# Two-layer modulated sequence backbone with convolution, recurrence, Fourier, spatial-gating and MLP blocks

A Trainium2 kernel in Tile, and a series of changes to it. Each change is traced through the code, then its result is given.

The kernel runs two layers over six 128-token tiles; each layer has a mixing phase, driven by the letters of `STEPS`, and an MLP phase. Working buffers come from `Heap`, which hands out columns of one SBUF arena, and `placed` gives each place an F32 tensor and an F32R tensor over the same bytes. Weights are listed as `Unit` objects, loaded ahead by `pump`, and, unless marked raw, split into a rounded high part and a remainder; `mm` then issues three F32R products per block into PSUM, where `mm` tiles have three slots and `aux` tiles two. ScalarE and VectorE evacuate the results; they and GpSimd normalise and gate them. Tile places the semaphores, while manual edges in `_emit` fix the order of the products and those in `behind` the order of activation-table users.

## The inputs

The reference program's inputs, by name, type and shape:

~~~text
x: float32 [1, 512, 1024]
c: float32 [1, 1024]
ctx: float32 [1, 256, 1024]
c_ctx: float32 [1024]
w_mod: float32 [2, 1024, 6144]
b_mod: float32 [2, 6144]
w_in: float32 [2, 1024, 1792]
conv_w: float32 [2, 4, 512]
conv_b: float32 [2, 512]
lru_wa: float32 [2, 2, 8, 64, 64]
lru_ba: float32 [2, 2, 512]
lru_wx: float32 [2, 2, 8, 64, 64]
lru_bx: float32 [2, 2, 512]
lru_lam: float32 [2, 2, 512]
sg_ws: float32 [2, 4, 128, 128]
sg_b: float32 [2, 4, 128]
fourier_w: float32 [2, 4, 64, 64]
g_mix: float32 [2, 1024]
w_out: float32 [2, 1024, 1024]
ln1_g: float32 [2, 1024]
ln1_b: float32 [2, 1024]
w_up: float32 [2, 1024, 5632]
w_down: float32 [2, 2816, 1024]
ln2_g: float32 [2, 1024]
ln2_b: float32 [2, 1024]
~~~

## The kernel

This version passes the check below. Parts that the changes do not touch are left out, as marked.

~~~python
import math
from contextlib import ExitStack
import numpy as np
import concourse.bass as bass
import concourse.tile as tile
from concourse import mybir
from concourse._compat import with_exitstack
F32 = mybir.dt.float32
F32R = mybir.dt.float32r
AF = mybir.ActivationFunctionType
ALU = mybir.AluOpType
AX = mybir.AxisListType
P = 128
D = 1024
SEQ = 512
CTX = 256
DEPTH = 2
KC = D // P
NC_T = CTX // P
NL_T = SEQ // P
NT = NC_T + NL_T
TOK = CTX + SEQ
D_A = 512
MA = D_A // P
D_IN = 1792
D_FF = 2816
NFF = D_FF // P
N_MOD = 6
GRID_W = 64
HEAD = 64
EPS = 1e-6
ALPHA = (2 * DEPTH) ** 0.25
EPS_X = EPS * ALPHA * ALPHA
ARENA = 51200
GRAN = 128
AGE = 30
LRU_LAG = 20
LOAD_AGE = 30
FF_GROUPS = ((0, 4), (4, 8), (8, 12), (12, 17), (17, 22))
OUT_ORDER = (0, 1, 2, 3, 4, 5, 6, 7)
MIX_MODS = ((4, 5, 6, 8, 7, 9), ())
BETWEEN = 2
START_RESERVE = 11000
MIX_RESERVE = (12000, 9000)
STEPS = ("feaekZeeppzssz6ssgpgpsssVvvsvUuuumgmcLccw7RmtgmmDm", "faeekeeZpsspszzcsppVcssvsvgULuDsugwgtg")
PARAMS_AT = 5
NEXT_AT = {6: 0, 7: 2, 9: 1, 10: 3, 12: 6, 13: 7, 15: 8, 16: 9, 18: 4, 19: 5}
class Heap:
    def __init__(self, n):
        self.n = n // GRAN
        self.used = [False] * self.n
        self.freed = [-1000.0] * self.n
        self.clock = 0.0
    def alloc(self, cols, must=True, age=AGE):
        need = -(-cols // GRAN)
        best = None
        i = 0
        while i < self.n:
# ... lines 59 to 61 left out
            j = i
            while j < self.n and not self.used[j]:
                j += 1
            if j - i >= need:
                for s in {i, j - need}:
                    recent = max(0, age - (self.clock - max(self.freed[s : s + need])))
                    waste = 0 if j - i == need else (4 if j - i > 4096 // GRAN else 8)
                    key = (recent + waste, s)
                    if best is None or key < best[0]:
                        best = (key, s)
            i = j
        if best is None:
            if must:
                gaps = "".join("." if not u else "#" for u in self.used[::2])
                raise RuntimeError(f"arena full: {cols} columns wanted, {self.free_cols()} free {gaps}")
            return None
        s = best[1]
        for i in range(s, s + need):
            self.used[i] = True
        return (s * GRAN, need)
    def free(self, slot, lag):
        s, need = slot[0] // GRAN, slot[1]
        for i in range(s, s + need):
            assert self.used[i]
            self.used[i] = False
            self.freed[i] = self.clock + lag
    def free_cols(self):
        return GRAN * (self.n - sum(self.used))
class Buf:
    def __init__(self, k, cols, must=True, age=AGE):
        self.k = k
        self.cols = cols
        self.slot = k.heap.alloc(cols, must, age)
    def ap(self, dt=F32):
        return self.k.placed(self.slot[0], self.cols, dt)
    @property
    def f(self):
        return self.ap()
    @property
    def r(self):
        return self.ap(F32R)
    def free(self, lag=0):
        self.k.heap.free(self.slot, lag)
        self.slot = None
class TensorEngine:
    def __init__(self, tc, heap):
        self.tc, self.heap, self.fixed, self.prev = tc, heap, False, None
    def _emit(self, f, *args, **kw):
        i = f(*args, **kw)
        if self.fixed and self.prev is not None:
            self.tc.add_manual_dep(
                i.ins, self.prev.ins.name, mybir.DependencyInfo(mybir.DependencyClass.NoSync, mybir.DependencyReason.DATA), reason="order of the products"
            )
        self.prev = i
        return i
    def matmul(self, out, lhsT, rhs, **kw):
        n = math.prod(rhs.shape[1:]) * (1 if rhs.dtype == F32R else 4) / 2400
        self.heap.clock += n / 4 if "tile_position" in kw else n
        return self._emit(self.tc.nc.tensor.matmul, out, lhsT, rhs, **kw)
    def transpose(self, *args, **kw):
        self.heap.clock += 0.1
        return self._emit(self.tc.nc.tensor.transpose, *args, **kw)
class Unit:
    def __init__(self, name, cols, load, scale=None, zero=False, raw=False):
        self.name, self.cols, self.load, self.scale, self.zero, self.raw = name, cols, load, scale, zero, raw
        self.low = self.high = None
        self.is_split = False
class Kernel:
    def __init__(self, ctx, tc, t):
        self.tc, self.nc, self.t = tc, tc.nc, t
        self.cp = ctx.enter_context(tc.tile_pool(name="consts", bufs=1))
        self.ps = ctx.enter_context(tc.tile_pool(name="psum", bufs=1, space=bass.MemoryType.PSUM))
        self.heap = Heap(ARENA)
        self.pe = TensorEngine(tc, self.heap)
        self.places = {}
        self.small_n = 0
    def placed(self, col, cols, dt):
        key = (col, cols, dt)
        if key not in self.places:
            name = f"{'f' if dt == F32 else 'r'}_{col}_{cols}"
            self.places[key] = self.nc.alloc_sbuf_tensor_at(name, [P, cols], dt, offset=self.t["arena"] + 4 * col)
        return self.places[key][:, :]
    def buf(self, cols):
        return Buf(self, cols)
    def psum_big(self):
        return self.ps.tile([P, 1024], F32, tag="mm", name="mm", bufs=3)
    def psum_aux(self):
        return self.ps.tile([P, 512], F32, tag="aux", name="aux", bufs=2)
    def small(self, cols):
        n = self.small_n % 24
        self.small_n += 1
        return self.smalls[:, n * 24 : n * 24 + cols]
    def mm(self, out, lh, rh, first, last):
        nc = self.nc
        (lH, lL), (rH, rL) = lh, rh
        self.pe.matmul(out, lH, rH, start=first, stop=False)
        self.pe.matmul(out, lH, rL, start=False, stop=False)
        self.pe.matmul(out, lL, rH, start=False, stop=last)
    def tt(self, eng, out, a, b, op):
        return eng.tensor_tensor(out=out, in0=a, in1=b, op=op)
    def split(self, h, low, src, eng="act", sub=None):
        if eng == "act":
            i = self.nc.scalar.activation(h, src, AF.Copy)
        else:
            i = self.nc.vector.tensor_copy(h, src)
        self.tt(sub or self.nc.vector, low, src, h.bitcast(F32), ALU.subtract)
        return i
    def behind(self, insts, firsts):
        for i in insts:
            for f in firsts:
                self.tc.add_manual_dep(
                    i.ins, f.ins.name, mybir.DependencyInfo(mybir.DependencyClass.NoSync, mybir.DependencyReason.DATA), reason="activation tables"
                )
    def in_turn(self, insts):
        self.behind(insts, self.turn)
        self.turn = insts
    def rstd(self, out, var, scale, eps):
        n = var.shape[-1]
        v = self.small(n)
        self.nc.vector.tensor_scalar(out=v, in0=var, scalar1=scale, scalar2=eps, op0=ALU.mult, op1=ALU.add)
        self.nc.gpsimd.tensor_tensor(out=out, in0=v, in1=self.neghalf[:, 0:n], op=ALU.pow)
    def pump(self, reserve):
        while self.next_load < len(self.units):
            u = self.units[self.next_load]
            if self.next_load - self.next_use >= self.depth:
                break
            owed = sum(v.cols for v in self.units[self.next_use : self.next_load] if not (v.raw or v.is_split))
            if self.heap.free_cols() < reserve + u.cols + self.owe * owed:
                break
            b = Buf(self, u.cols, must=False, age=LOAD_AGE) if u.cols else None
            if b is not None and b.slot is None:
                break
            self._load(u, b)
    def _load(self, u, b):
        u.low = b
        if u.zero:
            self.nc.gpsimd.memset(b.f, 0.0)
        u.load(b.f if b is not None else None)
        self.next_load += 1
    def _split(self, u, must=True):
        if u.is_split or u.raw or u.low is None:
            return
        b = Buf(self, u.cols, must)
        if b.slot is None:
            return
        u.is_split = True
        u.high = b
        if u.scale is None:
            self.split(u.high.r, u.low.r, u.low.f, self.weng, self.wsub)
        else:
            u.scale(u)
    def use(self, name):
        i = self.next_use
        u = self.units[i]
        assert u.name == name, (u.name, name)
        while self.next_load <= i:
            v = self.units[self.next_load]
            self._load(v, Buf(self, v.cols) if v.cols else None)
        self._split(u)
        self.next_use += 1
        for j in range(i + 1, min(i + 1 + self.ahead, self.next_load)):
            v = self.units[j]
            if self.heap.free_cols() >= v.cols + self.reserve:
                self._split(v, False)
        self.pump(self.reserve)
        return u
    def use_all(self, names):
        return [self.use(n) for n in names]
    def drop(self, u):
        u.low.free()
        if u.high is not None:
            u.high.free()
    def consts(self):
        nc, t, cp = self.nc, self.t, self.cp
        self.cst = cp.tile([P, 3 * P], F32, tag="cst", name="cst")
# ... lines 237 to 239 left out
        self.neghalf = cp.tile([P, 8], F32, tag="neghalf", name="neghalf")
        nc.vector.memset(self.neghalf, -0.5)
        self.ones = cp.tile([P, P], F32, tag="ones", name="ones")
        nc.vector.memset(self.ones, 1.0)
        self.smalls = cp.tile([P, 24 * 24], F32, tag="smalls", name="smalls")
        self.sel = cp.tile([P, 2, P], F32R, tag="sel", name="sel")
        self.onesr = cp.tile([P, P], F32R, tag="onesr", name="onesr")
        self.Xb = [self.buf(D) for _ in range(NT)]
        self.X = [b.f for b in self.Xb]
        self.XTb = [[self.buf(n * D) for n in (NC_T, NL_T)] for _ in range(2)]
        self.XTv = [[b.r.rearrange("p (t k n) -> p t k n", k=KC, n=P) for b in bs] for bs in self.XTb]
        self.stc = cp.tile([P, KC, 32], F32, tag="stc", name="stc")
        self.modT = cp.tile([P, 4, KC, 2], F32, tag="modT", name="modT")
        self.par = cp.tile([P, P], F32, tag="par", name="par")
        self.spl = cp.tile([P, 2, 8], F32, tag="spl", name="spl")
    def XT(self, a, b):
        s, o = (0, 0) if b <= NC_T else (1, NC_T)
        assert a >= o
        return tuple(v[s][:, a - o : b - o] for v in self.XTv)
    def lhs_tok(self, t_i, k):
        return tuple(x[:, 0, k, :] for x in self.XT(t_i, t_i + 1))
    def rhs_tok(self, a, b, k):
        return tuple(x[:, :, k, :] for x in self.XT(a, b))
# ... lines 263 to 276 left out
    def selectors(self):
        nc, t = self.nc, self.t
        sl = self.buf(2 * P)
        nc.sync.dma_start(out=sl.f, in_=t["k_sel"])
        nc.vector.tensor_copy(self.sel.rearrange("p s n -> p (s n)"), sl.f)
        nc.vector.tensor_copy(self.onesr, self.ones)
        sl.free()
    def load_tokens(self):
        nc, t = self.nc, self.t
        for i in range(NC_T):
            nc.sync.dma_start(out=self.X[i], in_=t["ctx"][0, i * P : (i + 1) * P, :])
        nc.gpsimd.dma_start(out=self.posr.f[0:8, :], in_=t["k_posr"])
        nc.gpsimd.dma_start(out=self.pos.f[:, 0:512], in_=t["k_posc"])
        for i in range(NL_T):
            nc.sync.dma_start(out=self.X[NC_T + i], in_=t["x"][0, i * P : (i + 1) * P, :])
    def first_tokens(self):
# ... lines 293 to 317 left out
        return part
    def first_cols(self, ti, st):
        nc = self.nc
        if ti % 2 == 0:
# ... lines 322 to 330 left out
    def first_mod(self, ks):
        nc = self.nc
        for k in ks:
            for s, a, b in ((1, 0, NC_T), (0, NC_T, NT)):
# ... lines 335 to 338 left out
                H, L = (x[:, :, k, :] for x in self.XT(a, b))
                nc.scalar.activation(H, y, AF.Copy)
                self.tt(nc.vector if s == 0 else nc.gpsimd, L, y, H.bitcast(F32), ALU.subtract)
    def first_proj(self, u, ps, ks):
        w = tuple(b.r.rearrange("p (k n) -> p k n", n=P) for b in (u.high, u.low))
        for k in ks:
            for a, b in ((0, NC_T), (NC_T, NT)):
                self.mm(ps[:, 256 + a * P : 256 + b * P], tuple(x[:, k, :] for x in w), self.rhs_tok(a, b, k), k == 0, k == KC - 1)
# ... lines 347 to 354 left out
        def first(m):
            us.append(self.use(f"in0.a{m}"))
            ps.append(self.psum_big())
            self.first_proj(us[m], ps[m], ka)
# ... lines 359 to 372 left out
    def params(self, l):
        self.params_cols(l)
        self.softplus()
    def params_cols(self, l):
        nc = self.nc
        u = self.use(f"par{l}")
        rows = u.low.f
        ps = self.psum_aux()
        self.pe.transpose(ps[:, 0:104], rows[0:104, :], self.ident[0:104, 0:104])
        nc.vector.tensor_copy(self.par[:, 0:104], ps[:, 0:104])
        self.drop(u)
# ... lines 384 to 401 left out
    def mlp_mods(self, l):
        at = {1: [(l, 10)], 2: [(l, 11)]}
        if l == 0:
            at.update({f: [(1, blk)] for f, blk in NEXT_AT.items()})
        halves = {}
        for f, mods in at.items():
            for m, blk in mods:
                for i in range(2):
                    halves.setdefault(f + i, []).append((m, blk, i))
        return halves
# ... lines 412 to 424 left out
    def mod_part(self, l, blk):
        ps = self.mod_block(l, blk)
        b = self.buf(512)
        self.nc.scalar.activation(b.f, ps, AF.Copy)
        return b
# ... lines 430 to 457 left out
    def mod_streams(self, m, blk):
        return 2 if m == 0 or blk < 4 else 1
# ... lines 460 to 500 left out
    def bcast_row(self, out, src):
        self.nc.sync.dma_start(out=out, in_=src.partition_broadcast(P))
    def gate_rows(self, l, j, ctx_too):
        bs = [self.buf(D) for _ in range(2 if ctx_too else 1)]
        for b in bs:
            self.bcast_row(b.f, self.t["b_mod"][l][j * D : (j + 1) * D])
        return bs, [b.f for b in bs]
    def ln_stats(self, x, eps, scale=None):
        nc = self.nc
        st = self.small(12).rearrange("p (c s) -> p c s", s=6)
        for c in range(2):
            nc.vector.bn_stats(out=st[:, c, :], in_=x[:, c * 512 : (c + 1) * 512])
        return self.ln_end(st, eps, scale)
    def ln_end(self, st, eps, scale=None):
        nc = self.nc
        mv = self.small(4)
# ... lines 517 to 523 left out
    def normal(self, x, stats=None):
        nc = self.nc
        mu, r = stats or self.ln_stats(x, EPS_X)
        n = self.buf(D)
        nm = self.small(4)[:, 0:1]
        nc.vector.scalar_tensor_tensor(out=nm, in0=mu, scalar=-1.0, in1=r, op0=ALU.mult, op1=ALU.mult)
        nc.scalar.activation(n.f, x, AF.Identity, bias=nm, scale=r)
        return n
    def modulate(self, ti, n, slot, eng):
        nc = self.nc
        s = 1 if ti < NC_T else 0
        for g in range(2):
# ... lines 536 to 547 left out
            H, L = (x[:, 0].rearrange("p k n -> p (k n)")[:, c] for x in self.XT(ti, ti + 1))
# ... lines 549 to 551 left out
        n.free()
    def post_ln(self, ti, st, g, b, last):
        nc = self.nc
        x = self.X[ti]
# ... lines 556 to 563 left out
    def ends(self, tiles, project, m, rows, slot, fill, cuts, done):
# ... lines 565 to 568 left out
        def run(n):
            for _ in range(min(n, len(fill))):
                fill.pop(0)()
        def mod(i):
            if 0 <= i and not last:
                ti = tiles[i]
                self.modulate(ti, ns.pop(ti), slot, nc.vector if i > len(tiles) - 3 else nc.gpsimd)
# ... lines 576 to 593 left out
        run(len(fill))
    def parts(self, names, chunks, early):
        us, ps = self.use_all(names[:early]), []
        def piece(j, i):
            if j == len(us):
                us.append(self.use(names[j]))
            if i == 0:
                ps.append(self.psum_big())
            a, b = chunks[i]
            w = tuple(x.r.rearrange("p (k n) -> p k n", n=P) for x in (us[j].high, us[j].low))
            for k in range(KC):
                self.mm(ps[j][:, 256 + a * P : 256 + b * P], tuple(x[:, k, :] for x in w), self.rhs_tok(a, b, k), k == 0, k == KC - 1)
            if i == len(chunks) - 1:
                self.drop(us[j])
        order = [(j, i) for i in range(len(chunks)) for j in range(early)]
        n = len(order) - early
        order = order[:n] + [(j, i) for i in range(len(chunks) - 1) for j in range(early, len(names))] + order[n:]
        order += [(j, len(chunks) - 1) for j in range(early, len(names))]
        return [lambda j=j, i=i: piece(j, i) for j, i in order], ps
    def ln_rows(self, l, which, last):
        bs = [self.buf(D), self.buf(D)]
        g, bb = (b.f for b in bs)
        self.bcast_row(g, self.t[f"ln{which}_g"][l])
        self.bcast_row(bb, self.t[f"ln{which}_b"][l])
        if not last:
            self.nc.gpsimd.tensor_scalar(out=bb, in0=bb, scalar1=ALPHA, scalar2=0.0, op0=ALU.mult, op1=ALU.add)
        return bs, g, bb
    def chan_proj(self, u, lo):
        ps = self.psum_big()
        w = tuple(b.r.rearrange("p (k n) -> p k n", n=P) for b in (u.high, u.low))
        for a, b in ((0, NC_T), (NC_T, NT)):
            if a * P >= lo:
                o = ps[:, 256 + a * P : 256 + b * P]
                for k in range(KC):
                    self.mm(o, tuple(x[:, k, :] for x in w), self.rhs_tok(a, b, k), k == 0, k == KC - 1)
        return ps
# ... lines 630 to 641 left out
    def conv_split(self, cv):
        xh, xl = self.buf(TOK), self.buf(TOK)
        self.split(xh.r, xl.r, cv[0].f)
        cv += [xh, xl]
# ... lines 646 to 707 left out
    def rms(self, y):
        nc = self.nc
        j = self.buf(256)
        ss = self.small(4)
        nc.scalar.activation(j.f, y, AF.Square, accum_out=ss[:, 0:1])
        j.free()
        self.rstd(ss[:, 1:2], ss[:, 0:1], 1.0 / 256, EPS)
        nc.vector.tensor_scalar(out=y, in0=y, scalar1=ss[:, 1:2], scalar2=None, op0=ALU.mult)
    def put_group(self, y, ti, k):
        n = y.shape[-1] // P
        ps = self.psum_aux()
        for q in range(n):
            self.pe.transpose(ps[:, q * P : (q + 1) * P], y[:, q * P : (q + 1) * P], self.ident)
        H, L = (x[:, :, k : k + 2, :] for x in self.XT(ti, ti + n // 2))
        src = ps[:, 0 : n * P].rearrange("p (t k n) -> p t k n", k=2, n=P)
        self.nc.scalar.activation(H, src, AF.Copy)
        self.nc.vector.tensor_tensor(out=L, in0=src, in1=H.bitcast(F32), op=ALU.subtract)
    def split_psum(self, h, low, src):
        self.nc.scalar.activation(h, src, AF.Copy)
        self.nc.vector.tensor_tensor(out=low, in0=src, in1=h.bitcast(F32), op=ALU.subtract)
# ... lines 728 to 738 left out
    def gating_maps(self, l):
        u = self.use(f"sg{l}")
        ws = [self.buf(512), self.buf(512)]
        ps = self.psum_aux()
        for h in range(4):
            self.pe.transpose(ps[:, h * P : (h + 1) * P], u.low.f[:, h * P : (h + 1) * P], self.ident)
        self.split_psum(ws[0].r, ws[1].r, ps)
        self.drop(u)
        return ws
    def fourier_in(self, u, lo):
        pz = self.chan_proj(u, lo)
        self.drop(u)
        zt = (self.buf(TOK), self.buf(TOK))
        self.split_psum(zt[0].r[:, lo:], zt[1].r[:, lo:], pz[:, 256 + lo : 1024])
        return zt
    def fourier_cols(self, tiles, bd, zt):
        bdv = tuple(b.r.rearrange("p (k n) -> p k n", n=256) for b in bd)
        zc = [(self.buf(512), self.buf(512)) for _ in tiles]
        for n, ti in enumerate(tiles):
            ps = self.psum_aux()
            o = ps.rearrange("p (c k e) -> p k c e", c=2, k=2)
            for k in range(2):
                self.mm(o[:, k], tuple(b.r[:, ti * P : (ti + 1) * P] for b in zt[k]), tuple(x[:, k, :].rearrange("p (c e) -> p c e", c=2) for x in bdv), True, True)
            self.split_psum(*(b.r for b in zc[n]), ps)
        return zc
    def fourier(self, l, tiles, zc, between):
        ctx_too = tiles[0] == 0
        zcv = [tuple(b.r.rearrange("p (c n) -> p c n", c=2) for b in pair) for pair in zc]
        late = []
        def positions(mat, base, cnt):
            for m in range(cnt):
                if base + m == BETWEEN:
                    between()
                ps = self.psum_aux()
                for c in range(2):
                    for j in range(cnt):
                        self.mm(
                            ps[:, 0:256], mat(c, j, m), tuple(x[:, c, :] for x in zcv[base + j]),
                            c == 0 and j == 0, c == 1 and j == cnt - 1,
                        )
                y = self.buf(256)
                self.nc.scalar.activation(y.f, ps[:, 0:256], AF.Copy)
                self.rms(y.f)
                late.append((y, tiles[base + m]))
                if len(late) > 1:
                    put()
            for pair in zc[base : base + cnt]:
                for b in pair:
                    b.free()
        def put():
            y, ti = late.pop(0)
            self.put_group(y.f, ti, 6)
            y.free()
        if ctx_too:
            uc = self.use("dftc")
            positions(lambda c, j, m: tuple(b.r[:, c * 512 + j * 256 + m * P : c * 512 + j * 256 + (m + 1) * P] for b in (uc.high, uc.low)), 0, NC_T)
            self.drop(uc)
        us = self.use_all([f"{nm}{l}.{q}" for nm in ("k_cosl", "k_sinl") for q in range(2)])
        def mat(c, j, m):
            u = us[2 * c + j // 2]
            o = (j % 2) * 512 + m * P
            return (u.high.r[:, o : o + P], u.low.r[:, o : o + P])
        positions(mat, NC_T if ctx_too else 0, NL_T)
        for u in us:
            self.drop(u)
        return put
    def gelu(self, out, ps, then=None):
        nc = self.nc
        def rest(src):
            self.behind([nc.scalar.activation(out, src, AF.Gelu)], self.turn)
            if then is not None:
                then()
        if self.hold:
            nc.scalar.activation(out, ps, AF.Copy)
            self.late.append(lambda: rest(out))
        else:
            rest(ps)
    def gating_in(self, tiles, half, pair, w, then=None):
        z = self.buf(512)
        ps = self.psum_aux()
        for n in range(2):
            for k in range(KC):
                o = ps[:, n * 256 : (n + 1) * 256]
                self.mm(o, self.lhs_tok(tiles[2 * pair + n], k), tuple(x[:, k % 4, :] for x in w[k // 4]), k == 0, k == KC - 1)
        self.gelu(z.f, ps, (lambda: then(z)) if then is not None else None)
        return z
    def gating_norm(self, pair, z, vb):
        nc = self.nc
        st, mv, rs = [self.small(24), self.small(24)], self.small(16), self.small(8)
        heads = [z.f[:, n * 256 + h * 64 : n * 256 + h * 64 + 64] for n in range(2) for h in range(4)]
        for i, v in enumerate(heads):
            nc.vector.bn_stats(out=st[i // 4][:, (i % 4) * 6 : (i % 4) * 6 + 6], in_=v)
        for i, v in enumerate(heads):
            nc.vector.bn_aggr(out=mv[:, i * 2 : i * 2 + 2], in_=st[i // 4][:, (i % 4) * 6 : (i % 4) * 6 + 6])
        self.rstd(rs, mv.rearrange("p (h s) -> p h s", s=2)[:, :, 1], 1.0, EPS)
        for i, v in enumerate(heads):
            nc.vector.tensor_scalar(out=v, in0=v, scalar1=mv[:, 2 * i : 2 * i + 1], scalar2=rs[:, i : i + 1], op0=ALU.subtract, op1=ALU.mult)
        src = z.f.rearrange("p (n h c) -> p h n c", n=2, c=64)
        H, L = (b.r.rearrange("p (h n c) -> p h n c", h=4, c=64)[:, :, 2 * pair : 2 * pair + 2, :] for b in vb)
        for h in range(4):
            self.split(H[:, h], L[:, h], src[:, h])
        z.free()
    def gating(self, tiles, ub, vb, ws):
        nc, par = self.nc, self.par
        n_t = len(tiles)
        for h in range(4):
            ps = self.psum_aux()
            lh = tuple(b.r[:, h * P : (h + 1) * P] for b in ws)
            o = ps[:, 0 : n_t * 64]
            self.mm(o, lh, tuple(b.r[:, h * n_t * 64 : (h + 1) * n_t * 64] for b in vb), True, True)
            for q, b in enumerate(ub):
                g = b.f.rearrange("p (n c) -> p n c", c=256)[:, :, h * 64 : (h + 1) * 64]
                src = o[:, q * 128 : (q + 1) * 128].rearrange("p (t c) -> p t c", c=64)
                nc.vector.scalar_tensor_tensor(out=g, in0=src, scalar=par[:, 100 + h : 101 + h], in1=g, op0=ALU.add, op1=ALU.mult)
        for b in vb + ws:
            b.free()
        for n in range(n_t):
            self.rms(ub[n // 2].f[:, n % 2 * 256 : n % 2 * 256 + 256])
    def mixing(self, l, first, gate_rows):
        nc, t = self.nc, self.t
        last = l == DEPTH - 1
        tiles = list(range(NC_T, NT)) if last else list(range(NT))
        lo = 256 if last else 0
        n0, n_t = tiles[0], len(tiles)
        self.reserve, self.owe, self.ahead, self.weng = MIX_RESERVE[l], 1, 2, "act"
        self.wsub = nc.gpsimd
        self.pe.fixed = True
        cv = []
        for m, ps in enumerate(first):
            cv.append(self.conv(m, ps))
            self.conv_split(cv[m])
        hs = {}
        parts, mods = {}, list(MIX_MODS[l])
        def mod(n=1):
            for blk in [b for b in parts if b not in (4, 5)]:
                self.mod_put(l, blk, parts.pop(blk))
            for _ in range(min(n, len(mods))):
                blk = mods.pop(0)
                parts[blk] = self.mod_part(l, blk)
        self.gw, gt, work, bd = [], [], [], []
        self.turn, self.late, self.hold = [], [], True
        done = {"e": 0, "p": 0}
        zt, zc, uv, ws = [], [], {"v": [], "u": []}, []
        m2b, rows = gate_rows or ([], [])
        vb = []
        held = {"z": [], "v": [], "u": []}
        sq = []
        def gate(m):
            u = self.use(f"in{l}.g{m}")
            ps = self.chan_proj(u, lo)
            self.drop(u)
            g = self.buf(TOK)
            sq.append(g)
            def rest():
                y = hs[m]
                nc.vector.tensor_tensor(out=y.f[:, lo:], in0=y.f[:, lo:], in1=g.f[:, lo:], op=ALU.mult)
                nc.scalar.activation(g.f[:, lo:], y.f[:, lo:], AF.Square)
                if m > 0:
                    self.tt(nc.gpsimd if m < MA - 1 else nc.vector, sq[0].f[:, lo:], sq[0].f[:, lo:], g.f[:, lo:], ALU.add)
                    g.free()
# ... lines 899 to 982 left out
        def group_a():
# ... lines 984 to 987 left out
            for m in range(MA):
                y = hs[m]
                nc.vector.tensor_tensor(out=y.f[:, lo:], in0=pr[:, 256 + lo : 1024], in1=y.f[:, lo:], op=ALU.mult)
                for a, b in ((0, NC_T), (NC_T, NT)):
                    if a >= n0:
                        H, L = (x[:, :, m, :] for x in self.XT(a, b))
# ... lines 994 to 1003 left out
        def project(ti, hf, o):
            c = slice(hf * 512, (hf + 1) * 512)
            for k in OUT_ORDER:
                self.mm(o, self.lhs_tok(ti, k), (wo[k].high.r[:, c], wo[k].low.r[:, c]), k == OUT_ORDER[0], k == OUT_ORDER[-1])
        def done():
            for u in wo.values():
                self.drop(u)
# ... lines 1011 to 1015 left out
    def chunks(self, lo):
        return [(a, a + 2) for a in range(lo // P, NT, 2)]
    def residual(self, ti, c, ps, m, eng):
        tb = self.buf(c.stop - c.start)
        self.nc.vector.tensor_tensor(out=tb.f, in0=ps[:, c], in1=m[:, c], op=ALU.mult)
        self.tt(eng, self.X[ti][:, c], self.X[ti][:, c], tb.f, ALU.add)
        tb.free()
# ... lines 1023 to 1037 left out
    def mlp(self, l, first):
# ... lines 1039 to 1047 left out
        for gi, (f0, f1) in enumerate(groups):
            while nxt < min(f1 + 1, NFF):
                hq[nxt] = self.up_block(l, nxt, lo, [first.pop(0) for _ in range(min(2, len(first)))])
                for m, blk in ready:
# ... lines 1052 to 1054 left out
                    elif blk in (4, 5):
                        rows = rows or self.gate_rows(m, 2, False)
                        self.mod_gate(acc, blk % 2, rows[1])
                    else:
                        self.mod_cols(m, blk, acc)
                ready = []
                if nxt == PARAMS_AT and not last:
                    self.params(1)
                for m, blk, i in self.mlp_mods(l).get(nxt, ()):
                    if i == 0:
                        parts[m, blk] = [self.buf(512) for _ in range(1 if last else self.mod_streams(m, blk))]
                    else:
                        ready.append((m, blk))
                    for q in (2 * i, 2 * i + 1):
                        self.mod_sum(m, blk, q, parts[m, blk])
                nxt += 1
            final = gi == len(groups) - 1
            if final:
                lnb, lg, lb = self.ln_rows(l, 2, last)
            ws = [[self.use(f"dn{l}.{gi}.{hf}.{q}") for q in range((f1 - f0 + 1) // 2)] for hf in range(2)]
            wv = [[tuple(b.r.rearrange("p (k n) -> p k n", n=512) for b in (u.high, u.low)) for u in us] for us in ws]
            def project(ti, hf, o):
                c = ti * P - lo
                for f in range(f0, f1):
                    self.mm(o, tuple(b.r[:, c : c + P] for b in hq[f]), tuple(q[:, (f - f0) % 2, :] for q in wv[hf][(f - f0) // 2]), f == f0, f == f1 - 1)
            def done():
                for u in ws[0] + ws[1]:
                    self.drop(u)
                for f in range(f0, f1):
                    for b in hq.pop(f):
                        b.free()
            if final:
                fill, ps = self.parts([f"in{l + 1}.a{m}" for m in range(3)], self.chunks(0), 2) if not last else ([], None)
                self.ends(tiles, project, m5, (lg, lb), None if last else 0, fill, (2, 2), done)
                if not last:
                    for b in self.Xb[:NC_T]:
                        b.free()
            else:
                for ti in tiles:
                    ps = self.psum_big()
                    for hf in range(2):
                        project(ti, hf, ps[:, hf * 512 : (hf + 1) * 512])
                    self.residual(ti, slice(0, D), ps, m5[1 if ti < NC_T else 0], nc.gpsimd)
                done()
        for b in m5b + lnb:
            b.free()
        return ps, rows
    def plan(self):
        nc, t = self.nc, self.t
        us = []
        def dma(src, pat, **kw):
            return lambda b: nc.sync.dma_start(out=b.rearrange(pat, **kw), in_=src)
        def mod(l, blk, qs=range(4)):
            for q in qs:
                src = t["w_mod"][l][q * 256 : (q + 1) * 256, blk * 512 : (blk + 1) * 512].rearrange("(k p) n -> p k n", p=P)
                us.append(Unit(f"mod{l}.{blk}.{q}", 1024, dma(src, "p (k n) -> p k n", n=512), raw=True))
        def cols(name, l, c0):
            src = t["w_in"][l][:, c0 : c0 + P].rearrange("(k p) n -> p k n", p=P)
            us.append(Unit(name, 1024, dma(src, "p (k n) -> p k n", n=P)))
        def gates(l, m):
            def load(b):
                v = b.rearrange("p (m x d e) -> p m x d e", m=2, x=2, d=2)
                for x, nm in enumerate(("lru_wa", "lru_wx")):
                    for d in range(2):
                        for par in range(2):
                            src = t[nm][l][d].rearrange("(m two) c e -> two c m e", two=2)[par, :, m : m + 2, :]
                            nc.sync.dma_start(out=v[par * 64 : par * 64 + 64, :, x, d, par * 64 : par * 64 + 64], in_=src)
            us.append(Unit(f"gw{l}.{m}", 1024, load, zero=True))
        def maps(l):
            def load(b):
                for par in range(2):
                    nc.sync.dma_start(
                        out=b[par * 64 : par * 64 + 64, :].rearrange("p (k n) -> p k n", n=P)[:, :, par * 64 : par * 64 + 64],
                        in_=t["fourier_w"][l].rearrange("(k two) c e -> two c k e", two=2)[par],
                    )
            us.append(Unit(f"fw{l}", 256, load, zero=True, raw=True))
        def spatial(l):
            us.append(Unit(f"sg{l}", 512, dma(t["sg_ws"][l].rearrange("h p q -> p h q"), "p (h q) -> p h q", q=P), raw=True))
        def wout(l, k):
            src = t["w_out"][l][k * P : (k + 1) * P, :]
            def scale(u):
                g = self.par[:, 92 + k : 93 + k]
                nc.scalar.activation(u.high.r, u.low.f, AF.Copy, scale=g)
                nc.vector.scalar_tensor_tensor(out=u.low.r, in0=u.low.f, scalar=g, in1=u.high.r.bitcast(F32), op0=ALU.mult, op1=ALU.subtract)
            us.append(Unit(f"out{l}.{k}", 1024, dma(src, "p n -> p n"), scale=scale))
        def up(l, f):
            for g in range(2):
                src = t["w_up"][l][:, g * D_FF + f * P : g * D_FF + (f + 1) * P].rearrange("(k p) n -> p k n", p=P)
                us.append(Unit(f"up{l}.{f}.{g}", 1024, dma(src, "p (k n) -> p k n", n=P)))
        def down(l, gi, f0, f1):
            for hf in range(2):
                for q in range((f1 - f0 + 1) // 2):
                    r0 = (f0 + 2 * q) * P
                    r1 = min(r0 + 256, f1 * P)
                    src = t["w_down"][l][r0:r1, hf * 512 : (hf + 1) * 512].rearrange("(k p) n -> p k n", p=P)
                    us.append(Unit(f"dn{l}.{gi}.{hf}.{q}", 4 * (r1 - r0), dma(src, "p (k n) -> p k n", n=512)))
        def dft(l):
            for nm in ("k_cosl", "k_sinl"):
                for q in range(2):
                    us.append(Unit(f"{nm}{l}.{q}", 1024, dma(t[nm][:, q * 1024 : (q + 1) * 1024], "p n -> p n")))
        def params(l):
            def load(b):
                def put(r0, n, src):
                    nc.sync.dma_start(out=b[r0 : r0 + n, :], in_=src)
                put(0, 48, t["b_mod"][l].rearrange("(r p) -> r p", p=P))
                put(48, 16, t["conv_w"][l].rearrange("k (m p) -> (k m) p", p=P))
                put(64, 4, t["conv_b"][l].rearrange("(m p) -> m p", p=P))
                put(68, 8, t["lru_ba"][l].rearrange("d (m p) -> (d m) p", p=P))
                put(76, 8, t["lru_bx"][l].rearrange("d (m p) -> (d m) p", p=P))
                put(84, 8, t["lru_lam"][l].rearrange("d (m p) -> (d m) p", p=P))
                put(92, 8, t["g_mix"][l].rearrange("(m p) -> m p", p=P))
                put(100, 4, t["sg_b"][l])
            us.append(Unit(f"par{l}", P, load, raw=True))
        for l in range(DEPTH):
            if l == 0:
# ... lines 1170 to 1180 left out
            mods, ng, ne = list(MIX_MODS[l]), 0, 0
            for x in STEPS[l]:
                if x == "Z":
                    for i in range(2):
# ... lines 1185 to 1194 left out
                    cols(f"in{l}.g{ng}", l, 512 + ng * P)
                    ng += 1
                elif x == "m":
                    mod(l, mods.pop(0))
                elif x == "w":
                    spatial(l)
                elif x in "UV":
                    for q in range(2):
                        c0 = 1280 if x == "V" else 1024
                        src = t["w_in"][l][q * 512 : (q + 1) * 512, c0 : c0 + 256].rearrange("(k p) n -> p k n", p=P)
                        us.append(Unit(f"in{l}.{x.lower()}{q}", 1024, dma(src, "p (k n) -> p k n", n=256)))
            if l == 0:
                us.append(Unit("dftc", 1024, dma(t["k_dftc"], "p n -> p n")))
            dft(l)
            for k in OUT_ORDER:
                wout(l, k)
            nxt = 0
            for gi, (f0, f1) in enumerate(FF_GROUPS):
                while nxt < min(f1 + 1, NFF):
                    up(l, nxt)
                    if l == 0 and nxt == PARAMS_AT:
                        params(1)
                    for m, blk, i in self.mlp_mods(l).get(nxt, ()):
                        mod(m, blk, (2 * i, 2 * i + 1))
                    nxt += 1
# ... lines 1220 to 1226 left out
    def run(self):
# ... lines 1228 to 1233 left out
        self.pump(self.reserve)
        self.pe.fixed = True
        ps = self.head(self.first_tokens())
        self.depth = 12
# ... lines 1238 to 1243 left out
def backbone_kernel(ctx: ExitStack, tc: tile.TileContext, t: dict):
    Kernel(ctx, tc, t).run()
def shape_constants():
    i = np.arange(P)
    ident = np.eye(P)
    def dft(n):
        a = 2.0 * np.pi * (np.outer(np.arange(n), np.arange(n)) % n) / n
        return np.cos(a), np.sin(a)
    c64, s64 = dft(HEAD)
    k_small = np.concatenate([ident, np.kron(np.eye(2), c64) / 8.0, np.kron(np.eye(2), s64) / 8.0], 1)
    def tiles(a):
        return a.reshape(-1, P, a.shape[1]).transpose(1, 0, 2).reshape(P, -1)
    cl, sl = dft(SEQ)
    cc, sc = dft(CTX)
    k_dftc = np.concatenate([tiles(cc), -tiles(sc)], 1) / np.sqrt(CTX)
    quarter = D // 4
    freqs = np.power(np.float32(10000.0), -np.arange(quarter, dtype=np.float32) / np.float32(quarter)).astype(np.float32)
    def enc(p):
        ang = (p.astype(np.float32)[:, None] * freqs[None, :]).astype(np.float64)
        return np.concatenate([np.sin(ang), np.cos(ang)], -1)
    onehot = np.zeros((8, NL_T, P))
    for t in range(NL_T):
        onehot[2 * t + i // GRID_W, t, i] = 1.0
    sel = np.stack([(i % 32 == s)[:, None] * np.ones((1, P)) for s in range(2)], 1)
    out = {
        "k_small": k_small,
        "k_sel": sel.reshape(P, 2 * P),
        "k_posc": ALPHA * enc(i % GRID_W),
        "k_posr": np.concatenate([ALPHA * enc(np.arange(8)), onehot.reshape(8, NL_T * P)], 1),
        "k_cosl": tiles(cl) / np.sqrt(SEQ),
        "k_sinl": -tiles(sl) / np.sqrt(SEQ),
        "k_dftc": k_dftc,
    }
    return {k: np.ascontiguousarray(v, dtype=np.float32) for k, v in out.items()}
_INS = [
    "x", "c", "ctx", "c_ctx", "w_mod", "b_mod", "w_in", "conv_w", "conv_b", "lru_wa", "lru_ba", "lru_wx", "lru_bx", "lru_lam",
    "sg_ws", "sg_b", "fourier_w", "g_mix", "w_out", "ln1_g", "ln1_b", "w_up", "w_down", "ln2_g", "ln2_b",
]
_OUT = ((1, SEQ, D), "float32")
def kernel(**inputs):
    import concourse.bacc as _bacc
    from concourse.bass_utils import run_bass_kernel_spmd as _run
    nc = _bacc.Bacc("TRN2", target_bir_lowering=False, num_devices=1)
    arrays, t = {}, {}
    named = [(n, np.ascontiguousarray(inputs[n])) for n in _INS] + list(shape_constants().items())
    for name, a in named:
        arrays[f"in_{name}_dram"] = a
        t[name] = nc.dram_tensor(f"in_{name}_dram", a.shape, mybir.dt.from_np(a.dtype), kind="ExternalInput").ap()
    t["out"] = nc.dram_tensor("out_0_dram", _OUT[0], mybir.dt.float32, kind="ExternalOutput").ap()
    nc.alloc_sbuf_tensor("arena", [P, ARENA], F32)
# ... lines 1294 to 1299 left out
~~~

## The check

Each version is built for the chip and then run in the instruction-level simulator with its race detector on. The run must end, and the outputs must be finite and agree with the reference within bounds. A version can fail by a data race (a PSUM bank conflict among them), a semaphore race, a deadlock, NaN or inf, wrong values, a read of memory that it has not written, or a refusal by the build. The simulator fills memory that was never written with NaN and refuses most reads of bytes that still belong to an earlier tile. Tile gives a tile its slot at its first write; tiles of one tag take their slots in the order in which the code first writes them, while other ready work may be reordered; a deadlock over slots is found when the kernel is built.

## Change 1, to the kernel above

This one passes the check and is taken as given; a later change starts from it.

~~~diff
--- before.py
+++ after.py
@@ -42,7 +42,7 @@
 BETWEEN = 2
 START_RESERVE = 11000
 MIX_RESERVE = (12000, 9000)
-STEPS = ("feaekZeeppzssz6ssgpgpsssVvvsvUuuumgmcLccw7RmtgmmDm", "faeekeeZpsspszzcsppVcssvsvgULuDsugwgtg")
+STEPS = ("feaekZeeppzssz6ssgpgpsssVvvsvUuuumgmcLccw7RmtgmmmD", "faeekeeZpsspszzcsppVcssvvgULusDsugwgtg")
 PARAMS_AT = 5
 NEXT_AT = {6: 0, 7: 2, 9: 1, 10: 3, 12: 6, 13: 7, 15: 8, 16: 9, 18: 4, 19: 5}
 class Heap:
@@ -824,19 +824,21 @@
         return z
     def gating_norm(self, pair, z, vb):
         nc = self.nc
-        st, mv, rs = [self.small(24), self.small(24)], self.small(16), self.small(8)
-        heads = [z.f[:, n * 256 + h * 64 : n * 256 + h * 64 + 64] for n in range(2) for h in range(4)]
-        for i, v in enumerate(heads):
-            nc.vector.bn_stats(out=st[i // 4][:, (i % 4) * 6 : (i % 4) * 6 + 6], in_=v)
-        for i, v in enumerate(heads):
-            nc.vector.bn_aggr(out=mv[:, i * 2 : i * 2 + 2], in_=st[i // 4][:, (i % 4) * 6 : (i % 4) * 6 + 6])
-        self.rstd(rs, mv.rearrange("p (h s) -> p h s", s=2)[:, :, 1], 1.0, EPS)
-        for i, v in enumerate(heads):
-            nc.vector.tensor_scalar(out=v, in0=v, scalar1=mv[:, 2 * i : 2 * i + 1], scalar2=rs[:, i : i + 1], op0=ALU.subtract, op1=ALU.mult)
+        su, sq, rs = self.small(8), self.small(8), self.small(8)
+        zv = z.f.rearrange("p (g c) -> p g c", c=64)
+        def wide(x):
+            return x.unsqueeze(2).to_broadcast([P, 8, 64])
+        nc.vector.tensor_reduce(out=su, in_=zv, axis=AX.X, op=ALU.add)
+        nc.vector.scalar_tensor_tensor(out=zv, in0=wide(su), scalar=-1.0 / 64, in1=zv, op0=ALU.mult, op1=ALU.add)
         src = z.f.rearrange("p (n h c) -> p h n c", n=2, c=64)
-        H, L = (b.r.rearrange("p (h n c) -> p h n c", h=4, c=64)[:, :, 2 * pair : 2 * pair + 2, :] for b in vb)
-        for h in range(4):
-            self.split(H[:, h], L[:, h], src[:, h])
+        here = (slice(None), slice(None), slice(2 * pair, 2 * pair + 2))
+        j = vb[1].f.rearrange("p (h n c) -> p h n c", h=4, c=64)[here]
+        nc.scalar.activation(j, src, AF.Square)
+        nc.vector.tensor_reduce(out=sq.rearrange("p (n h) -> p h n", n=2), in_=j, axis=AX.X, op=ALU.add)
+        self.rstd(rs, sq, 1.0 / 64, EPS)
+        nc.vector.tensor_tensor(out=zv, in0=zv, in1=wide(rs), op=ALU.mult)
+        H, L = (b.r.rearrange("p (h n c) -> p h n c", h=4, c=64)[here] for b in vb)
+        self.split(H, L, src)
         z.free()
     def gating(self, tiles, ub, vb, ws):
         nc, par = self.nc, self.par
~~~

## Change 2, on top of change 1

~~~diff
--- before.py
+++ after.py
@@ -42,7 +42,7 @@
 BETWEEN = 2
 START_RESERVE = 11000
 MIX_RESERVE = (12000, 9000)
-STEPS = ("feaekZeeppzssz6ssgpgpsssVvvsvUuuumgmcLccw7RmtgmmmD", "faeekeeZpsspszzcsppVcssvvgULusDsugwgtg")
+STEPS = ("feaekZeeppzssz6ssgpgpsssVvvsvUuuumgmcLccw7RmtgmmDm", "faeekeeZpsspszzcsppVcssvsvgULuDsugwgtg")
 PARAMS_AT = 5
 NEXT_AT = {6: 0, 7: 2, 9: 1, 10: 3, 12: 6, 13: 7, 15: 8, 16: 9, 18: 4, 19: 5}
 class Heap:
@@ -122,8 +122,9 @@
         self.heap.clock += 0.1
         return self._emit(self.tc.nc.tensor.transpose, *args, **kw)
 class Unit:
-    def __init__(self, name, cols, load, scale=None, zero=False, raw=False):
+    def __init__(self, name, cols, load, scale=None, zero=False, raw=False, rounded=False):
         self.name, self.cols, self.load, self.scale, self.zero, self.raw = name, cols, load, scale, zero, raw
+        self.rounded = rounded
         self.low = self.high = None
         self.is_split = False
 class Kernel:
@@ -196,7 +197,7 @@
         u.low = b
         if u.zero:
             self.nc.gpsimd.memset(b.f, 0.0)
-        u.load(b.f if b is not None else None)
+        u.load(b.r if u.rounded else b.f if b is not None else None)
         self.next_load += 1
     def _split(self, u, must=True):
         if u.is_split or u.raw or u.low is None:
@@ -789,15 +790,16 @@
             y, ti = late.pop(0)
             self.put_group(y.f, ti, 6)
             y.free()
+        def halves(u):
+            return u.low.r[:, 0:512], u.low.r[:, 512:1024]
         if ctx_too:
-            uc = self.use("dftc")
-            positions(lambda c, j, m: tuple(b.r[:, c * 512 + j * 256 + m * P : c * 512 + j * 256 + (m + 1) * P] for b in (uc.high, uc.low)), 0, NC_T)
-            self.drop(uc)
-        us = self.use_all([f"{nm}{l}.{q}" for nm in ("k_cosl", "k_sinl") for q in range(2)])
+            uc = self.use_all(["dftc0", "dftc1"])
+            positions(lambda c, j, m: tuple(b[:, j * 256 + m * P : j * 256 + (m + 1) * P] for b in halves(uc[c])), 0, NC_T)
+            for u in uc:
+                self.drop(u)
+        us = self.use_all([f"{nm}{l}.{q}" for nm in ("k_cosl", "k_sinl") for q in range(NL_T)])
         def mat(c, j, m):
-            u = us[2 * c + j // 2]
-            o = (j % 2) * 512 + m * P
-            return (u.high.r[:, o : o + P], u.low.r[:, o : o + P])
+            return tuple(b[:, m * P : (m + 1) * P] for b in halves(us[4 * c + j]))
         positions(mat, NC_T if ctx_too else 0, NL_T)
         for u in us:
             self.drop(u)
@@ -1106,6 +1108,8 @@
         us = []
         def dma(src, pat, **kw):
             return lambda b: nc.sync.dma_start(out=b.rearrange(pat, **kw), in_=src)
+        def pool(src):
+            return lambda b: nc.gpsimd.dma_start(out=b, in_=src)
         def mod(l, blk, qs=range(4)):
             for q in qs:
                 src = t["w_mod"][l][q * 256 : (q + 1) * 256, blk * 512 : (blk + 1) * 512].rearrange("(k p) n -> p k n", p=P)
@@ -1152,8 +1156,8 @@
                     us.append(Unit(f"dn{l}.{gi}.{hf}.{q}", 4 * (r1 - r0), dma(src, "p (k n) -> p k n", n=512)))
         def dft(l):
             for nm in ("k_cosl", "k_sinl"):
-                for q in range(2):
-                    us.append(Unit(f"{nm}{l}.{q}", 1024, dma(t[nm][:, q * 1024 : (q + 1) * 1024], "p n -> p n")))
+                for q in range(NL_T):
+                    us.append(Unit(f"{nm}{l}.{q}", 1024, pool(t[nm][:, q * 1024 : (q + 1) * 1024]), raw=True, rounded=True))
         def params(l):
             def load(b):
                 def put(r0, n, src):
@@ -1206,7 +1210,8 @@
                         src = t["w_in"][l][q * 512 : (q + 1) * 512, c0 : c0 + 256].rearrange("(k p) n -> p k n", p=P)
                         us.append(Unit(f"in{l}.{x.lower()}{q}", 1024, dma(src, "p (k n) -> p k n", n=256)))
             if l == 0:
-                us.append(Unit("dftc", 1024, dma(t["k_dftc"], "p n -> p n")))
+                for q in range(2):
+                    us.append(Unit(f"dftc{q}", 1024, pool(t["k_dftc"][:, q * 1024 : (q + 1) * 1024]), raw=True, rounded=True))
             dft(l)
             for k in OUT_ORDER:
                 wout(l, k)
@@ -1258,6 +1263,12 @@
     cl, sl = dft(SEQ)
     cc, sc = dft(CTX)
     k_dftc = np.concatenate([tiles(cc), -tiles(sc)], 1) / np.sqrt(CTX)
+    def parts(a):
+        a = np.ascontiguousarray(a, dtype=np.float32)
+        u = a.view(np.uint32)
+        high = ((u + 0x7FF + ((u >> 12) & 1)) & np.uint32(0xFFFFF000)).view(np.float32)
+        both = np.stack([high, a - high], 1).reshape(P, 2, -1, 512)
+        return both.transpose(0, 2, 1, 3).reshape(P, -1)
     quarter = D // 4
     freqs = np.power(np.float32(10000.0), -np.arange(quarter, dtype=np.float32) / np.float32(quarter)).astype(np.float32)
     def enc(p):
@@ -1272,9 +1283,9 @@
         "k_sel": sel.reshape(P, 2 * P),
         "k_posc": ALPHA * enc(i % GRID_W),
         "k_posr": np.concatenate([ALPHA * enc(np.arange(8)), onehot.reshape(8, NL_T * P)], 1),
-        "k_cosl": tiles(cl) / np.sqrt(SEQ),
-        "k_sinl": -tiles(sl) / np.sqrt(SEQ),
-        "k_dftc": k_dftc,
+        "k_cosl": parts(tiles(cl) / np.sqrt(SEQ)),
+        "k_sinl": parts(-tiles(sl) / np.sqrt(SEQ)),
+        "k_dftc": parts(k_dftc),
     }
     return {k: np.ascontiguousarray(v, dtype=np.float32) for k, v in out.items()}
 _INS = [
~~~

The change splits the DFT matrices into high and low parts on the host, loads them through gpsimd DMAs into F32R views as raw units, and restores the earlier STEPS. Two things are to be checked: whether the block layout made by parts matches the slices that halves and mat take, and whether a DMA from F32 DRAM into b.r leaves operands that the F32R products may read.

`tiles(cl)` is [128, 2048], row block j at columns 512j. `parts` reshapes the stacked pair to [P, 2, 4, 512] and transposes to [P, 4, 2, 512], so columns 1024q to 1024q + 1023 hold block q's 512 high values and then its 512 low ones. `halves` cuts at 512, and `us[4 * c + j]` picks block j of the cosine or sine. `k_dftc` gives two such units, one per c, with offset `j * 256 + m * P` inside a half. Every slice meets its block.

`rounded=True` sends `b.r` to `u.load`, so `nc.gpsimd.dma_start` has an F32R destination. The Trainium skill's DMA page counts that as a cast, allowed only from GpSimd. `placed` caches by column, size and dtype, so `u.low.r` in `halves` is the tensor that the DMA wrote, and Tile orders the products behind it.

`raw=True` ends `_split` early and leaves `u.high` as None, which `drop` allows. Eight units of 1024 columns equal the former four with two parts each.

Verdict: it passes the check.

Result: the version passed the check.

## Change 3, on top of change 2

~~~diff
--- before.py
+++ after.py
@@ -1157,7 +1157,7 @@
         def dft(l):
             for nm in ("k_cosl", "k_sinl"):
                 for q in range(NL_T):
-                    us.append(Unit(f"{nm}{l}.{q}", 1024, pool(t[nm][:, q * 1024 : (q + 1) * 1024]), raw=True, rounded=True))
+                    us.append(Unit(f"{nm}{l}.{q}", 1024, dma(t[nm][:, q * 1024 : (q + 1) * 1024], "p n -> p n"), raw=True))
         def params(l):
             def load(b):
                 def put(r0, n, src):
~~~

The change loads the k_cosl and k_sinl units with nc.sync DMAs into the F32 view, where gpsimd DMAs filled the F32R view before. Two things are to be checked: whether the build accepts F32R matmul operands read through u.low.r when their bytes were written through u.low.f, and whether those reads are ordered after the DMAs although the two views are separate tensors.

The new line moves F32 from DRAM into an F32 view, so the DMA casts nothing and may be issued from `nc.sync`. `mat` still hands `self.mm` slices of `u.low.r`, F32R against the F32R views of `zc`. The operand types of the products are those of the version it starts from.

`rounded` is now False, so `_load` passes `b.f`, and the DMA writes the `f_` tensor of the place. `raw=True` makes `_split` return at `if u.is_split or u.raw or u.low is None:`, ahead of the subtraction that writes `u.low.r` for ordinary units. The bytes thus belong to the `f_` tensor, whose DMA wrote them. In layer 0, after the context tiles, the first product of `positions(mat, ...)` has c = 0, j = 0, m = 0 and reads columns 0 to 127 of `us[0].low.r`, unit `k_cosl0.0`.

Even behind a finished DMA, that read uses an `r_` tensor over bytes that another tensor holds, and the simulator refuses it. A chip has no such ownership: a product that waits for the DMA to land would read the intended words.

Verdict: it reads memory that it has not written, or goes out of bounds.

Result: the version read memory that it had not written, or went out of bounds.

~~~text
RuntimeError: Attempt to read data for sbuf tensor r_19456_1024_2090 (id: 198) accessed memory that's potentially conflicting with
  - f_19456_1024_1717 (line 143, id: 163)
~~~

## Change 4, on top of change 2

~~~diff
--- before.py
+++ after.py
@@ -1211,7 +1211,7 @@
                         us.append(Unit(f"in{l}.{x.lower()}{q}", 1024, dma(src, "p (k n) -> p k n", n=256)))
             if l == 0:
                 for q in range(2):
-                    us.append(Unit(f"dftc{q}", 1024, pool(t["k_dftc"][:, q * 1024 : (q + 1) * 1024]), raw=True, rounded=True))
+                    us.append(Unit(f"dftc{q}", 1024, dma(t["k_dftc"][:, q * 1024 : (q + 1) * 1024], "p n -> p n"), raw=True))
             dft(l)
             for k in OUT_ORDER:
                 wout(l, k)
~~~

The change loads the two dftc units with nc.sync DMAs into the F32 view, while k_cosl and k_sinl keep their gpsimd DMAs into F32R views. Two things are to be checked: whether the reads of dftc0 and dftc1 through u.low.r wait for DMAs that write through b.f, and whether the build accepts F32R matmul operands whose writer is a plain F32 DMA.

With `rounded` left False, `_load` hands `b.f` to the `nc.sync` DMA of `dftc0` and `dftc1`. `placed` keys its tensors by column, size and dtype, so the DMA writes an `f_` tensor while `halves` returns slices of the `r_` tensor at the same place. `raw=True` ends `_split` before it calls `self.split`, whose subtraction gives ordinary units their write through `u.low.r`.

In layer 0 `ctx_too` is true and the context `positions` call comes before the `k_cosl` units are used. Its first product, c = 0, j = 0, m = 0, reads columns 0 to 127 of `uc[0].low.r`. Waiting for the DMA does not settle this: once it has landed, the bytes belong to the `f_` tensor, and the simulator refuses a read of them through another. On a chip both names address the same words, so a product issued after the DMA has landed would read the words that it wrote.

The build sees an F32-to-F32 DMA, which needs no cast, and products whose operands are still F32R. The refusal comes at the first context product.

Verdict: it reads memory that it has not written, or goes out of bounds.

Result: the version read memory that it had not written, or went out of bounds.

~~~text
RuntimeError: Attempt to read data for sbuf tensor r_30080_1024_453 (id: 65) accessed memory that's potentially conflicting with
  - f_30080_1024_148 (line 143, id: 49)
~~~
